# A change to a kernel

A Trainium2 kernel in raw Bass. Each change is traced through the code before it is run; then its result is given, and at the end why.

## The inputs

From the reference program:

~~~python
D_MODEL = 1024
BATCH = 1
SEQ = 1024
DEPTH = 2
SSM_HEADS = 16
SSM_HEAD_DIM = 64
SSM_INNER = SSM_HEADS * SSM_HEAD_DIM
SSM_GROUPS = 2
SSM_STATE = 128
SSM_CONV = 5
SSM_CHUNK = 128
SSM_XBC = SSM_INNER + 2 * SSM_GROUPS * SSM_STATE
POOL_WIDTH = D_MODEL
POOL_WINDOWS = (2, 4, 8, 16)
POOL_GROUP = POOL_WIDTH // len(POOL_WINDOWS)
EVEN_IN = SSM_INNER + SSM_XBC + 2 * SSM_HEADS + POOL_WIDTH
EVEN_MIX = SSM_INNER + POOL_WIDTH
ATT_HEADS = 8
ATT_HEAD_DIM = 64
ATT_BLOCK = 128
REL_BUCKETS = 32
REL_MAX_DIST = 128
FF = 2816
FF_CONV = 3
EPS = 1e-6
N_EVEN = (DEPTH + 1) // 2
N_ODD = DEPTH // 2
kernel_name = 'hybrid_ssd_pool_diffattn_encoder'
~~~

The reference program's inputs, by name, type and shape:

~~~text
x: float32 [1, 1024, 1024]
c: float32 [1, 1024]
norm_g: float32 [2, 4, 1024]
w_ada: float32 [2, 1024, 6144]
b_ada: float32 [2, 6144]
e_w_in: float32 [1, 1024, 3616]
e_conv_w: float32 [1, 5, 1536]
e_conv_b: float32 [1, 1536]
e_dt_bias: float32 [1, 2, 16]
e_a_log: float32 [1, 2, 16]
e_d_skip: float32 [1, 16]
e_ssm_norm: float32 [1, 1024]
e_pool_w: float32 [1, 4, 256, 256]
e_pool_scale: float32 [1, 1024]
e_w_out: float32 [1, 2048, 1024]
o_w_qkv: float32 [1, 1024, 3072]
o_lam_q1: float32 [1, 64]
o_lam_k1: float32 [1, 64]
o_lam_q2: float32 [1, 64]
o_lam_k2: float32 [1, 64]
o_subln: float32 [1, 128]
o_w_o: float32 [1, 1024, 1024]
rel_table: float32 [32, 8]
f_w_up: float32 [2, 1024, 5632]
f_conv_w: float32 [2, 3, 2816]
f_conv_b: float32 [2, 2816]
f_w_down: float32 [2, 2816, 1024]
~~~

## The kernel

This version passes the check below. Parts that the changes do not touch are left out, as marked.

~~~python
from contextlib import ExitStack, contextmanager
import numpy as np
import concourse.bass as bass
from concourse import mybir
P = 128
SEQ = 1024
D = 1024
KT = D // P
CH = SEQ // P
HALF = 512
SSM_HEADS, SSM_HEAD_DIM, SSM_GROUPS, SSM_STATE = 16, 64, 2, 128
HPG = SSM_HEADS // SSM_GROUPS
# ... lines 13 to 27 left out
P_BADA, P_C, P_SSMN, P_PSC, P_SUBLN = 0, 96, 104, 112, 120
# ... lines 29 to 39 left out
    def __init__(self, sem, unit=1):
        self.sem, self.unit, self.n, self.i, self.per = sem, unit, 0, None, 0
    def at(self, back=0):
        v = (self.n - back) * self.unit
        return v if self.i is None else v + self.i * (self.per * self.unit)
# ... lines 45 to 58 left out
def build(nc, io, out, stop="end", dbg=None):
    ctx = ExitStack()
    with ctx:
        base = (nc.sbuf_base + 31) // 32 * 32
        KB = 1024
        def at(name, kb, shape, dt=F32):
            return nc.alloc_sbuf_tensor_at(name, shape, dt, offset=base + int(kb * KB))
        def sem(name):
            return ctx.enter_context(nc.semaphore(name))
# ... lines 68 to 73 left out
        AR = 120
# ... lines 75 to 110 left out
        pG = ctx.enter_context(nc.psum_tensor("psum_gemm", [P, 2, 1024], F32))
        pM = ctx.enter_context(nc.psum_tensor("psum_misc", [P, 2, 1024], F32))
# ... lines 113 to 142 left out
        s_small = sem("dve_small_done")
# ... lines 144 to 159 left out
        def split_hi(act, u0, i=0):
# ... lines 161 to 164 left out
            act.activation(w_hi[:, s], w_raw[:, s], ACT.Copy).then_inc(s_hi, 1)
        def split_lo(dve, u0, i=0):
            s = u0 % 2
            dve.wait_ge(s_hi, u0 + 1 + 2 * i)
            dve.tensor_tensor(w_lo[:, s], w_raw[:, s], w_hi[:, s].bitcast(F32), ALU.subtract).then_inc(s_lo, 1)
        def gemm_tile(pe, u0, ps, nk=KT, cw=P, m=0, rh=None, rl=None, k_wait=None, ks=None):
            s = u0 % 2
            for k in ks or range(nk):
# ... lines 173 to 176 left out
                for n in range(2):
                    o, c = ps[:, n * HALF:(n + 1) * HALF], slice(n * HALF, (n + 1) * HALF)
                    pe.matmul(o, wh, rh[:, k, c], start=(k == 0), stop=False)
                    pe.matmul(o, wh, rl[:, k, c], start=False, stop=False)
                for n in range(2):
                    o, c = ps[:, n * HALF:(n + 1) * HALF], slice(n * HALF, (n + 1) * HALF)
# ... lines 183 to 203 left out
        def o_square_dve(dve, e, k):
# ... lines 205 to 207 left out
            dve.tensor_tensor(sq_sum[:], sq_sum[:], sq[:, k % 2], ALU.add).then_inc(s_addV, 1)
# ... lines 209 to 212 left out
        def add_squares(eng, e, dst, src, added):
            eng.wait_ge(s_sq, KT * e + max(dst, src) + 1)
            eng.tensor_tensor(O[:, dst], O[:, dst], O[:, src], ALU.add).then_inc(added, 1)
        def sums_pe(pe, tile, first=True, last=True):
            for c in range(CH):
                mm = pe.matmul(pM[:, 1, c:c + 1], tile[:, c * P:(c + 1) * P], ones[:, 0:1],
                               start=(first and c == 0), stop=last, skip_group_check=True)
# ... lines 220 to 223 left out
        def rows_pe(pe, e):
            pe.wait_ge(s_rs, e + 1)
            for c in range(CH):
                last = pe.matmul(pM[:, rows_slot(e), c * P:(c + 1) * P], rs[:, c:c + 1].to_broadcast([P, P]), ident[:],
                                 start=True, stop=True)
            last.then_inc(s_R, 1)
        def std_act(act, e):
            act.wait_ge(s_squ, e + 1)
            act.activation(std[:, 0:8], pM[:, 1, 0:8], ACT.Sqrt, bias=eps[:, 0:1], scale=1.0 / D).then_inc(s_std, 1)
# ... lines 233 to 245 left out
        def residual(who, eng, e, g):
# ... lines 247 to 262 left out
            elif who == "dve":
                rstd_dve(eng, e)
                for k in scale_dve(eng, e, O, g):
                    if k not in RES_POOL:
                        eng.wait_ge(s_t1, KT * e + k + 1)
                        eng.tensor_tensor(X[:, k], X[:, k], O[:, k], ALU.add).then_inc(s_resV, 1)
# ... lines 269 to 275 left out
            else:
                for k in RES_POOL:
                    eng.wait_ge(s_t1, KT * e + k + 1)
                    eng.tensor_tensor(X[:, k], X[:, k], O[:, k], ALU.add).then_inc(s_resP, 1)
                    if k == 0 and not last:
                        add_squares(eng, e + 1, 0, 1, s_addP)
        def norm(who, eng, e, src, a, b, between=None):
            between = between or (lambda eng: None)
            n = splits[e]
            def lo(k, done):
# ... lines 286 to 288 left out
                if b and who == "dve":
                    i = eng.scalar_tensor_tensor(Hl[:, k], O[:, k], b(k), Hh[:, k].bitcast(F32), ALU.add, ALU.subtract)
                else:
                    i = eng.tensor_tensor(Hl[:, k], O[:, k], Hh[:, k].bitcast(F32), ALU.subtract)
# ... lines 293 to 296 left out
            elif who == "act":
                std_act(eng, e)
                between(eng)
                for k in range(KT):
# ... lines 301 to 306 left out
                    else:
                        eng.activation(Hh[:, k], O[:, k], ACT.Copy).then_inc(s_nh, 1)
# ... lines 309 to 352 left out
        def ada_dve(dve, b):
            w = ada_src(dve, b)
            n = 7 * (ada_owner(b)[1] - 1)
            for k in range(KT):
# ... lines 357 to 363 left out
                elif k < KT - 1:
                    dve.scalar_tensor_tensor(w[:, 0], w[:, k], c, w[:, 0], ALU.mult, ALU.add).then_inc(s_avc, 1)
                else:
                    dve.scalar_tensor_tensor(ada_r[b % 2][:], w[:, k], c, w[:, 0], ALU.mult, ALU.add).then_inc(s_adaV, 1)
        def ada_pool(pool, b, i=0, per=0):
            w = ada_src(pool, b, i, per)
            n = 3 * (ada_owner(b)[1] - 1) + 3 * per * i
            c = cs_c[:].rearrange("p (k o) -> p k o", o=1).to_broadcast([P, KT, 256])
            pool.tensor_tensor(w, w, c, ALU.mult).then_inc(s_apc, 1)
            pool.wait_ge(s_apc, n + 1)
            pool.tensor_tensor(w[:, 0:4], w[:, 0:4], w[:, 4:8], ALU.add).then_inc(s_apc, 1)
            pool.wait_ge(s_apc, n + 2)
            pool.tensor_tensor(w[:, 0:2], w[:, 0:2], w[:, 2:4], ALU.add).then_inc(s_apc, 1)
# ... lines 377 to 379 left out
            pool.tensor_tensor(ada_r[b % 2][:], w[:, 0], w[:, 1], ALU.add).then_inc(s_adaP, 1)
# ... lines 381 to 415 left out
        def sp_program(sp):
# ... lines 417 to 433 left out
            for n in range(2):
                sp.dma_start(xin[:, :, n * HALF:(n + 1) * HALF],
                             io["x"][0].rearrange("(c p) d -> p c d", p=P)[:, :, n * HALF:(n + 1) * HALF]
# ... lines 437 to 451 left out
            sp.dma_start(edge[:], io["pool_edge"].rearrange("(o g) e -> o g e", o=1).to_broadcast([P, 4, 16])
# ... lines 453 to 511 left out
        def setup_pool(pool):
# ... lines 513 to 525 left out
            pool.wait_ge(s_small, 1)
        PR = (121, 124, 122, 66)
        def setup_pe(pe):
# ... lines 529 to 546 left out
            for n in range(4):
                pe.matmul(pG[0:8, n // 2, (n % 2) * HALF:(n % 2) * HALF + HALF], relt[:], onehot[:, n * HALF:(n + 1) * HALF],
# ... lines 549 to 557 left out
        def setup_dve(dve):
# ... lines 559 to 573 left out
            dve.scalar_tensor_tensor(nlam[:, 0:1], nlam[:, 2:3], -LAM_INIT, nlam[:, 1:2], ALU.add, ALU.subtract
# ... lines 575 to 578 left out
            for n in range(4):
                dve.wait_ge(s_f, n + 2)
                dve.tensor_copy(frow[:, n * HALF:(n + 1) * HALF], pG[0:8, n // 2, (n % 2) * HALF:(n % 2) * HALF + HALF]
# ... lines 582 to 588 left out
        def first_mods_dve(dve):
# ... lines 590 to 598 left out
            dve.tensor_tensor(mods[:, 0:16], pM[:, 1, 512:528], par[:, 0, 0:16], ALU.add).then_inc(s_mods, 1)
            dve.wait_ge(s_mods, 1)
            scale_coef(dve, 0, 0)
            dve.wait_ge(s_small, 1)
        def scale_coef(dve, layer, half):
            m = mods[:, layer * 48 + half * 24 + 8:layer * 48 + half * 24 + 16]
            g = par[:, 1, P_NG + layer * 32 + half * 16:P_NG + layer * 32 + half * 16 + 8]
            dve.scalar_tensor_tensor(coef[:, layer * 4 + half * 2], m, 1.0, g, ALU.add, ALU.mult).then_inc(s_small, 1)
        def gate_coef(dve, layer, half):
            m = mods[:, layer * 48 + half * 24 + 16:layer * 48 + half * 24 + 24]
            g = par[:, 1, P_NG + layer * 32 + half * 16 + 8:P_NG + layer * 32 + half * 16 + 16]
            dve.tensor_tensor(coef[:, layer * 4 + half * 2 + 1], m, g, ALU.mult).then_inc(s_small, 1)
# ... lines 611 to 613 left out
        def inproj_pe(pe):
# ... lines 615 to 618 left out
            def pool_product(n):
                pe.wait_ge(s_pg, 2 * (n + 1))
                g = 3 - n
                for m in range(2):
                    for n in range(2):
# ... lines 624 to 626 left out
                        for k in range(2):
                            last = pe.matmul(pM[:, (q % 3) // 2, (q % 3) % 2 * HALF:(q % 3) % 2 * HALF + HALF],
                                             pool_w[:, 2 * g + k, m * P:(m + 1) * P],
                                             pg[:, k, n * HALF:(n + 1) * HALF], start=(k == 0), stop=(k == 1))
# ... lines 631 to 662 left out
        def inproj_act(act):
            act.wait_ge(s_used, 1)
            act.activation(dt_row[96:128, :], pG[96:128, 0, :], ACT.Copy).then_inc(s_evin[0], 1)
            split_hi(act, 2)
            def yp_evac(q):
# ... lines 668 to 671 left out
                act.activation(ca[:, m, n * HALF:(n + 1) * HALF],
                               pM[:, (q % 3) // 2, (q % 3) % 2 * HALF:(q % 3) % 2 * HALF + HALF], ACT.Copy,
                               scale=par[:, 0, P_PSC + 2 * g + m:P_PSC + 2 * g + m + 1]).then_inc(s_ype, 1)
            act.wait_ge(s_init, 4)
            for j in range(8):
# ... lines 677 to 680 left out
                act.activation(up[:, j % 2, 8:8 + SEQ], pG[:, u % 2], ACT.Copy).then_inc(s_evin[u % 2], 1)
# ... lines 682 to 687 left out
            with act.Fori(0, 6) as i:
                for s in range(2):
                    u = U_XS + s
                    act.wait_ge(s_used, u + 1 + 2 * i)
                    act.activation(cp[:, s, 2:2 + SEQ], pG[:, u % 2], ACT.Copy).then_inc(s_evin[u % 2], 1)
# ... lines 693 to 704 left out
        def inproj_dve(dve):
# ... lines 706 to 715 left out
            for j in range(8):
# ... lines 717 to 729 left out
                dve.scalar_tensor_tensor(pg[:, s], w[:, s, 8:8 + SEQ], 1.0 / POOL_WINDOWS[g],
                                         up[:, s, 8:8 + SEQ], ALU.mult, ALU.subtract).then_inc(s_pg, 1)
# ... lines 732 to 735 left out
            with loop(dve, 6, ((ch, 8),)) as i:
                for s in range(2):
                    u = U_XS + s
                    dve.wait_ge(s_evin[u % 2], u // 2 + 1 + i)
                    for k in range(5):
                        w = par[:, 1, ds(P_CW + k * 12 + s + 2 * i, 1)]
                        o, x_ = ca[:, s], cp[:, s, k:k + SEQ]
                        if k == 0:
                            dve.tensor_scalar(o, x_, w, par[:, 2, ds(P_CB + s + 2 * i, 1)], ALU.mult, ALU.add
                                              ).then_inc(s_cch, 1)
                        else:
                            dve.wait_ge(s_cch, ch.next())
                            dve.scalar_tensor_tensor(o, x_, w, o, ALU.mult, ALU.add
# ... lines 749 to 755 left out
            dve.tensor_tensor(mods[:, 16:96], pM[:, 1, 528:608], par[:, 0, 16:96], ALU.add).then_inc(s_mods, 1)
# ... lines 757 to 762 left out
        def inproj_pool(pool):
# ... lines 764 to 770 left out
            for j in range(8):
# ... lines 772 to 775 left out
                for lv, (src, dst, off, lo, hi) in enumerate(((up, ta, None, 1, 1040), (ta, tb, 1, 2, 1039),
# ... lines 777 to 781 left out
                    pool.tensor_tensor(dst[:, s, lo:hi], src[:, s, l:l + n], src[:, s, r:r + n], ALU.add
# ... lines 783 to 809 left out
        def split_O_act(act, n):
            for k in range(KT):
                if k in (0, LOAD_A):
                    act.wait_ge(s_ypl[k > 0], 16 * (n + 1))
                act.activation(Hh[:, k], O[:, k], ACT.Copy).then_inc(s_oh, 1)
        def split_O_dve(dve, n):
            for k in range(KT):
                dve.wait_ge(s_oh, KT * n + k + 1)
                dve.tensor_tensor(Hl[:, k], O[:, k], Hh[:, k].bitcast(F32), ALU.subtract).then_inc(s_ol, 1)
# ... lines 819 to 832 left out
        def outb_act(act):
            split_O_act(act, 0)
            act.wait_ge(s_ol, KT)
            for j in range(8):
# ... lines 837 to 839 left out
                act.activation(O[:, j % 2], pG[:, j % 2], ACT.Copy).then_inc(s_evb, 1)
# ... lines 841 to 844 left out
                split_lo(dve, U_OUTB + j + 2)
        def outb_pool(pool):
            load_tiles(pool, O, yp_dram)
            for j in range(8):
                pool.wait_ge(s_evb, j + 1)
                pool.dma_start(acc_dram[j], O[:, j % 2]).then_inc(s_accs[j % 2], 16)
            for s in range(2):
                pool.wait_ge(s_accs[s], 64)
        xS = at("x_S", 32, [P, CH, 1024])
        yS = at("y_S", 64, [P, CH, 1024])
        BS = at("B_S", AR + 48, [P, CH, 256])
        Gm = at("G_scores", AR + 56, [P, 2, SEQ])
        tri = at("tri", AR + 64, [P, 2, P])
        mask = at("mask", AR + 65, [P, 2, P])
        maskR = at("mask_r", AR + 66, [P, 2, P], F32R)
        identR = at("ident_r", AR + 67, [P, P], F32R)
        T2 = at("cs_rows", AR + 68, [64, SEQ], F32R)
        csb = at("exp_bias", AR + 72, [P, CH, 32])
        dtT = at("dt_T", AR + 73, [32, SEQ])
        sel = at("sel", AR + 77, [64, 32])
        selR = at("sel_r", AR + 77.25, [64, 32], F32R)
        dskip = at("d_skip", AR + 77.5, [P, 16])
        dtb = at("dt_bias", AR + 77.625, [P, 32])
        alog = at("a_log", AR + 77.75, [P, 32])
        dtS = at("dt_S", AR + 78, [P, CH, 32])
        offE = at("off_decay", AR + 79, [P, CH, 32])
        wS = at("state_weight", AR + 80, [P, CH, 32])
        dec = at("chunk_decay", AR + 81, [P, CH, 32])
        sp_ = at("softplus", AR, [P, 8, 256])
        aS = at("a_S", AR + 8, [P, CH, 32])
        csS = at("cs_S", AR + 9, [P, CH, 32])
        totS = at("tot_S", AR + 10, [P, CH, 32])
        arg = at("exp_args", AR + 11, [P, 2, CH, 32])
        w0 = at("w0", AR + 13, [P, CH, 32])
        E_ = at("decays", AR, [P, 2, 2, SEQ])
        W_ = at("chunk_weights", AR + 16, [P, 2, SEQ])
        xw = at("x_w", AR, [P, 2, 1024])
        tmp = at("off_tmp", AR + 8, [P, 2, 1024])
# ... lines 883 to 889 stand in the diff
                                           sem("cs_rows_lo"))
        s_dif, s_exp, s_M, s_xd, s_y, s_yev = ([sem("diff0"), sem("diff1")], sem("exp_done"), sem("weights_done"),
                                               sem("forward_dt"), sem("y_done"), sem("y_evacuated"))
        s_sum = sem("directions_added")
        s_xw, s_Sp, s_st, s_off, s_tmp, s_yacc = ([sem("xw0"), sem("xw1")], [sem("S0"), sem("S1")],
                                                  [sem("st0"), sem("st1")], [sem("off0"), sem("off1")],
                                                  [sem("offtmp0"), sem("offtmp1")], sem("y_accumulated"))
        s_std2 = [sem("st_decayed0"), sem("st_decayed1")]
        s_yt, s_yz = sem("y_transposed"), sem("y_gated")
        s_acl = sem("acc_loaded")
        s_eva = sem("outa_evacuated")
        NC_CONST = 14
        def ssd1_pool(pool):
            pool.dma_start(dtT[:], dt_dram).then_inc(s_sdl, 16)
            pool.dma_start(dskip[:], io["e_d_skip"].to_broadcast([P, 16])).then_inc(s_sdl, 16)
            pool.dma_start(dtb[:], io["e_dt_bias"].rearrange("a b c -> a (b c)").to_broadcast([P, 32])).then_inc(s_sdl, 16)
            pool.dma_start(alog[:], io["e_a_log"].rearrange("a b c -> a (b c)").to_broadcast([P, 32])).then_inc(s_sdl, 16)
            pool.memset(tri[:], 1.0).then_inc(s_sc, 1)
            pool.memset(mask[:], 0.0).then_inc(s_sc, 1)
            pool.memset(sel[:], 0.0).then_inc(s_sc, 1)
            pool.wait_ge(s_sc, 3)
            for d in range(2):
                pool.affine_select(out=tri[:, d], in_=tri[:, d], compare_op=ALU.is_ge, fill=0.0, base=-d,
                                   pattern=[[1, P]], channel_multiplier=-1).then_inc(s_sc, 1)
            for d, sg in ((0, 1), (1, -1)):
                pool.affine_select(out=mask[:, d], in_=mask[:, d], compare_op=ALU.is_ge, fill=MASKED, base=0,
                                   pattern=[[sg, P]], channel_multiplier=-sg).then_inc(s_sc, 1)
            n = 7
            for half in range(2):
                for d in range(2):
                    pool.wait_ge(s_sc, n)
                    pool.affine_select(out=sel[:, 16 * d:16 * d + 16], in_=sel[:, 16 * d:16 * d + 16],
                                       compare_op=ALU.not_equal, fill=1.0 - 2.0 * d, base=-16 * d - 32 * half,
                                       pattern=[[-1, 16]], channel_multiplier=1).then_inc(s_sc, 1)
                    n += 1
            pool.wait_ge(s_sc, n)
            pool.tensor_copy(maskR[:], mask[:]).then_inc(s_sc, 1)
            pool.tensor_copy(identR[:], ident[:]).then_inc(s_sc, 1)
            pool.tensor_copy(selR[:], sel[:]).then_inc(s_sc, 1)
            assert n + 3 == NC_CONST
            pool.wait_ge(s_sdl, 64)
        def ssd1_pe(pe):
            for c in range(CH):
                s = c % 2
                if c >= 2:
                    pe.wait_ge(s_xsc[s], c // 2)
                for j in range(KT):
                    last = pe.transpose(pG[:, s, j * P:(j + 1) * P], xbc[:, j, c * P:(c + 1) * P], ident[:])
                last.then_inc(s_xst[s], 1)
            for c in range(CH):
                for g in range(2):
                    o = (c % 4) * 256 + g * P
                    last = pe.transpose(pM[:, c // 4, o:o + P], xbc[:, 8 + g, c * P:(c + 1) * P], ident[:])
            last.then_inc(s_bt, 1)
            pe.wait_ge(s_bc, 2)
            for g in range(2):
                for c in range(CH):
                    cc = slice(c * P, (c + 1) * P)
                    last = pe.matmul(pM[:, g, cc], xbc[:, 8 + g, cc], xbc[:, 10 + g, cc], start=True, stop=True)
                last.then_inc(s_bt, 1)
            pe.wait_ge(s_xsc[0], 4)
            pe.wait_ge(s_sdl, 64)
            for c in range(CH):
                last = pe.transpose(pG[:, 0, c * 32:(c + 1) * 32], dtT[:, c * P:(c + 1) * P], ident[0:32, 0:32])
            last.then_inc(s_bt, 1)
        def ssd1_act(act):
            for c in range(0, CH, 2):
                act.wait_ge(s_xst[0], c // 2 + 1)
# ... lines 958 to 964 stand in the diff
                dve.tensor_copy(xS[:, c], pG[:, 1]).then_inc(s_xsc[1], 1)
            dve.wait_ge(s_bt, 1)
            for h in range(2):
                dve.tensor_copy(BS[:, 4 * h:4 * h + 4].rearrange("p c n -> p (c n)"), pM[:, h]).then_inc(s_bc, 1)
        def ssd2_dve(dve):
            n = [0]
            def then(ins):
                ins.then_inc(s_sp, 1)
                n[0] += 1
                dve.wait_ge(s_sp, n[0])
            v, ax, e, d, z, z2, p, r = (sp_[:, k] for k in range(8))
            v3 = v.rearrange("p (c h) -> p c h", c=CH)
            then(dve.tensor_tensor(v3, pG[:, 0, 0:256].rearrange("p (c h) -> p c h", c=CH),
                                   dtb[:].rearrange("p (o h) -> p o h", o=1).to_broadcast([P, CH, 32]), ALU.add))
            then(dve.scalar_tensor_tensor(ax, v, -1.0, v, ALU.mult, ALU.max))
            dve.wait_ge(s_spe, 1)
            then(dve.tensor_scalar(d, e, 2.0, None, ALU.add))
            then(dve.reciprocal(z2, d))
            then(dve.tensor_tensor(z, e, z2, ALU.mult))
            then(dve.tensor_tensor(z2, z, z, ALU.mult))
            then(dve.tensor_scalar(p, z2, 1.0 / 15, None, ALU.mult))
            for k in (13, 11, 9, 7, 5, 3):
                then(dve.scalar_tensor_tensor(p, p, 1.0 / k, z2, ALU.add, ALU.mult))
            then(dve.scalar_tensor_tensor(p, p, 1.0, z, ALU.add, ALU.mult))
            then(dve.tensor_scalar(r, v, 0.0, None, ALU.max))
            then(dve.scalar_tensor_tensor(dtS[:].rearrange("p c h -> p (c h)"), p, 2.0, r, ALU.mult, ALU.add))
            dve.wait_ge(s_spe, 2)
            na = alog[:].rearrange("p (o h) -> p o h", o=1).to_broadcast([P, CH, 32])
            then(dve.scalar_tensor_tensor(aS[:], dtS[:], -1.0, na, ALU.mult, ALU.mult))
            assert n[0] == 17, n
            dve.wait_ge(s_cs2, 1)
            f, b = slice(0, 16), slice(16, 32)
            cf = pM[:, 0, 0:128].rearrange("p (c h) -> p c h", c=CH)
            cb = pM[:, 0, 128:256].rearrange("p (c h) -> p c h", c=CH)
            dve.tensor_copy(csS[:, :, f], cf).then_inc(s_csc, 1)
            dve.tensor_copy(csS[:, :, b], cb).then_inc(s_csc, 1)
            dve.tensor_copy(totS[:].rearrange("p c h -> p (c h)"), pM[:, 0, 512:768]).then_inc(s_csc, 1)
            dve.wait_ge(s_csc, 3)
            dve.tensor_copy(arg[:, 0, :, f], csS[:, :, f]).then_inc(s_csc, 1)
            dve.tensor_tensor(arg[:, 0, :, b], totS[:, :, b], csS[:, :, b], ALU.subtract).then_inc(s_csc, 1)
            dve.tensor_tensor(arg[:, 1, :, f], totS[:, :, f], csS[:, :, f], ALU.subtract).then_inc(s_csc, 1)
# ... lines 1006 to 1011 left out
            dve.tensor_tensor(T2[32:64, :], pG[0:32, 1], T2[0:32, :].bitcast(F32), ALU.subtract).then_inc(s_T2l, 1)
        def ssd2_act(act):
            act.wait_ge(s_sp, 2)
            act.activation(sp_[:, 2], sp_[:, 1], ACT.Exp, scale=-1.0).then_inc(s_spe, 1)
# ... lines 1016 to 1021 left out
            act.activation(T2[0:32, :], pG[0:32, 1], ACT.Copy).then_inc(s_T2h, 1)
# ... lines 1023 to 1031 left out
        def diag_pe(pe):
            def y_of(h):
# ... lines 1034 to 1036 left out
                ps = pM[:, (h % 4) // 2, (h % 2) * HALF:(h % 2) * HALF + HALF]
# ... lines 1038 to 1041 left out
            for h in range(SSM_HEADS):
                for d in range(2):
# ... lines 1044 to 1046 left out
                    for n in range(2):
                        pe.matmul(pG[:, d, n * HALF:(n + 1) * HALF], selR[:, hd:hd + 1].to_broadcast([64, P]),
                                  T2[:, n * HALF:(n + 1) * HALF], start=True, stop=False)
                    for n in range(2):
                        o = pG[:, d, n * HALF:(n + 1) * HALF]
                        last = pe.matmul(o, identR[:], maskR[:, d:d + 1].to_broadcast([P, 4, P]), start=False, stop=True)
# ... lines 1053 to 1069 left out
        def dt_of(d, h):
            return dtS[:, :, 16 * d + h:16 * d + h + 1].to_broadcast([P, CH, P])
# ... lines 1072 to 1076 left out
        def diag_dve(dve):
            def evac(h):
                dve.wait_ge(s_y, h + 1)
                ps = pM[:, (h % 4) // 2, (h % 2) * HALF:(h % 2) * HALF + HALF].rearrange("p (c q) -> p c q", c=CH)
                dve.scalar_tensor_tensor(yS[:, :, h * 64:(h + 1) * 64], xS[:, :, h * 64:(h + 1) * 64],
                                         dskip[:, h:h + 1], ps, ALU.mult, ALU.add).then_inc(s_yev, 1)
            for h in range(SSM_HEADS):
# ... lines 1084 to 1090 left out
                dve.tensor_tensor(E_[:, h % 2, 1], E_[:, h % 2, 1], E_[:, h % 2, 0], ALU.add).then_inc(s_sum, 1)
# ... lines 1092 to 1094 left out
                dve.tensor_tensor(W_[:, h % 2], E_[:, h % 2, 1], Gm[:, h // HPG], ALU.mult).then_inc(s_M, 1)
            for h in range(SSM_HEADS - 3, SSM_HEADS):
                evac(h)
        def heads_of(t, c, d):
            return t[:, c, 16 * d:16 * d + 16].rearrange("p (h o) -> p h o", o=1).to_broadcast([P, 16, 64])
        def as_heads(ap):
            return ap.rearrange("p (h q) -> p h q", h=16)
        def off_pe(pe):
            for t in range(CH):
                for d in range(2):
                    c = t if d == 0 else CH - 1 - t
                    if t >= 1:
# ... lines 1107 to 1109 left out
                        for g in range(2):
                            last = pe.matmul(pM[:, d, g * HALF:(g + 1) * HALF], xbc[:, 10 + g, c * P:(c + 1) * P],
                                             st[:, d, g * HALF:(g + 1) * HALF], start=True, stop=True)
                        last.then_inc(s_off[d], 1)
                    if t < CH - 1:
                        pe.wait_ge(s_xw[d], t + 1)
                        for g in range(2):
                            last = pe.matmul(pG[:, d, g * HALF:(g + 1) * HALF], BS[:, c, g * P:(g + 1) * P],
                                             xw[:, d, g * HALF:(g + 1) * HALF], start=True, stop=True)
                        last.then_inc(s_Sp[d], 1)
        def off_pool(pool):
            n = [0]
            def acc(t, d):
# ... lines 1123 to 1126 left out
                pool.tensor_tensor(yS[:, c], yS[:, c], tmp[:, d], ALU.add).then_inc(s_yacc, 1)
# ... lines 1128 to 1139 left out
        def off_dve(dve):
            for t in range(CH):
                for d in range(2):
# ... lines 1143 to 1149 left out
                    if 1 <= t < CH - 1:
# ... lines 1151 to 1155 left out
                        dve.tensor_tensor(st[:, d], st[:, d], pG[:, d], ALU.add).then_inc(s_st[d], 1)
# ... lines 1157 to 1190 left out
        def outa_dve(dve):
            dve.wait_ge(s_acl, 16)
            for j in range(8):
                dve.wait_ge(s_used, U_OUTA + j + 1)
                dve.tensor_tensor(O[:, j], pG[:, j % 2], acc_in[:, j], ALU.add).then_inc(s_eva, 1)
# ... lines 1196 to 1235 left out
        def ffn_act(act, L, u0):
            def up(t, slot, uu, i):
                n = 22 * L + t
                act.wait_ge(s_used, uu + 1 + 12 * i)
                act.activation(gp[:, 1:1 + SEQ], pG[:, 0], ACT.Copy).then_inc(s_gev, 1)
# ... lines 1241 to 1245 left out
                act.activation(act_h[:, slot], gc[:], ACT.Copy).then_inc(s_ah, 1)
            def nxt(u, i):
                if u < U_END:
# ... lines 1249 to 1251 left out
                    act.activation(w_hi[:, s], w_raw[:, s], ACT.Copy).then_inc(s_hi, 1)
# ... lines 1253 to 1266 left out
        def ffn_dve(dve, L, u0):
            def nxt(u, i):
                if u < U_END:
                    s = u % 2
                    dve.wait_ge(s_hi, u + 1 + 12 * i)
                    dve.tensor_tensor(w_lo[:, s], w_raw[:, s], w_hi[:, s].bitcast(F32), ALU.subtract).then_inc(s_lo, 1)
            def up(t, slot, uu, i):
# ... lines 1274 to 1277 left out
                dve.tensor_scalar(gc[:], gp[:, 0:SEQ], cw[:, ds(P_FCW + t + 4 * i, 1)],
                                  par[:, 2, ds(P_FCB + n + 4 * i, 1)], ALU.mult, ALU.add).then_inc(s_fch, 1)
                dve.wait_ge(s_fch, 2 * n + 1 + 8 * i)
                dve.scalar_tensor_tensor(gc[:], gp[:, 1:1 + SEQ], cw[:, ds(P_FCW + 22 + t + 4 * i, 1)], gc[:],
                                         ALU.mult, ALU.add).then_inc(s_fch, 1)
                dve.wait_ge(s_fch, 2 * n + 2 + 8 * i)
                dve.scalar_tensor_tensor(gc[:], gp[:, 2:2 + SEQ], cw[:, ds(P_FCW + 44 + t + 4 * i, 1)], gc[:],
                                         ALU.mult, ALU.add).then_inc(s_fconv, 1)
                nxt(uu + 2, i)
                dve.wait_ge(s_fsilu, n + 1 + 4 * i)
                dve.wait_ge(s_used, uu + 2 + 12 * i)
                dve.tensor_tensor(gc[:], gc[:], pG[:, 1], ALU.mult).then_inc(s_vev, 1)
                nxt(uu + 3, i)
                dve.wait_ge(s_ah, n + 1 + 4 * i)
                dve.tensor_tensor(act_l[:, slot], gc[:], act_h[:, slot].bitcast(F32), ALU.subtract).then_inc(s_al, 1)
            def down(j, uu, i, cw, base_t, base_dn, squares=False):
                nm = cw // P
                for m in range(nm):
                    t = j * nm + m
                    if m == nm - 1:
                        dve.wait_ge(s_used, uu + 1 + 12 * i)
                    else:
                        dve.wait_ge(s_dn, 26 * L + base_dn + j * (nm - 1) + m + 1 + 4 * i)
                    dve.wait_ge(s_dev[t % 2], 24 * L + (base_t + t) // 2 + 1 + 4 * i)
                    dve.tensor_tensor(O[:, t], O[:, t], pM[:, t % 2], ALU.add).then_inc(s_dev[t % 2], 1)
                    if squares and t >= 2:
                        o_square_dve(dve, 4 + 4 * L, t - 1)
                nxt(uu + 2, i)
            for k in range(KT):
                dve.memset(O[:, k], 0.0).then_inc(s_init, 1)
            dve.memset(gp[:, 0:1], 0.0).then_inc(s_init, 1)
            dve.memset(gp[:, SEQ + 1:SEQ + 2], 0.0).then_inc(s_init, 1)
            dve.wait_ge(s_init, 8 + 10 * (L + 1))
            with dve.Fori(0, 5) as i:
                for t in range(4):
                    up(t, t, u0 + 2 * t, i)
                for j in range(4):
                    down(j, u0 + 8 + j, i, 256, 0, 0)
            for t in range(2):
                up(20 + t, t, u0 + 60 + 2 * t, 0)
            for j in range(2):
                down(j, u0 + 64 + j, 0, 512, 40, 20, True)
            o_square_dve(dve, 4 + 4 * L, KT - 1)
        q_s = at("q_split", AR, [P, 2, SEQ], F32R)
        k_h = at("k_hi", AR + 8, [P, 2, SEQ], F32R)
        k_l = at("k_lo", AR + 16, [P, 2, SEQ], F32R)
        v_t = at("v_T", AR + 24, [P, SEQ])
        v_h = at("v_hi", AR + 28, [P, CH, P], F32R)
        v_l = at("v_lo", AR + 32, [P, CH, P], F32R)
# ... lines 1327 to 1334 stand in the diff
                                              sem("v_hi_done"), sem("v_lo_done"))
        s_qk, s_add, s_nm, s_pe, s_r, s_a1, s_a2 = (sem("scores_done"), sem("bias_added"), sem("max_negated"),
                                                    sem("probs_done"), sem("sums_inverted"), sem("att1"), sem("att2"))
# ... lines 1338 to 1344 stand in the diff
            pe.wait_ge(s_lo, U_ATT + 1)
            gemm_tile(pe, U_ATT, pM[:, 0], rh=Hh, rl=Hl, k_wait=normed(pe, 5)).then_inc(s_used, 1)
        def att_pe(pe, hh, i, last_head=False):
            V = att_vals(hh, i)
            u0 = U_ATT + 3 * hh
            def o_norm(k):
                if k == 3:
                    pe.wait_ge(s_osq, V(1, 1))
                    o_sums_pe(pe, pG[:, 1])
                if k == 7:
                    pe.wait_ge(s_ors, V(1, 1))
                    o_rows_pe(pe, pG[:, 0])
            def scores(b):
                for m in range(2):
                    if b >= 1:
                        pe.wait_ge(s_add, V(16, 2 * b - 1 + m))
                    for n in range(2):
                        for part, kk in ((0, k_h), (1, k_l)):
                            last = pe.matmul(pM[:, m, n * HALF:(n + 1) * HALF], q_s[:, m, b * P:(b + 1) * P],
                                             kk[:, m, n * HALF:(n + 1) * HALF], start=(part == 0), stop=(part == 1))
                    last.then_inc(s_qk, 1)
            def first_scores(k):
                if k == 4:
                    pe.wait_ge(s_ql, V(6, 6))
                    scores(0)
                if k == 7:
                    scores(1)
            def next_k(ks):
                if not last_head:
                    part = gemm_tile(pe, u0 + 3, pM[:, 0], rh=Hh, rl=Hl, ks=ks)
                    if KT - 1 in ks:
                        part.then_inc(s_used, 1)
            for j, ps, hook in ((1, pM[:, 1], o_norm), (2, pG[:, 1], first_scores)):
                pe.wait_ge(s_lo, u0 + j + 1 + 6 * i)
                gemm_tile(pe, u0 + j, ps, rh=Hh, rl=Hl, k_wait=hook).then_inc(s_used, 1)
            pe.wait_ge(s_of, V(1, 1))
            pe.wait_ge(s_vt, V(1, 1))
            for c in range(CH):
                last = pe.transpose(pG[:, 0, c * P:(c + 1) * P], v_t[:, c * P:(c + 1) * P], ident[:])
            last.then_inc(s_vT, 1)
            for b in range(CH):
                if b + 2 < CH:
                    scores(b + 2)
                elif b == CH - 2:
                    pe.wait_ge(s_add, V(16, 15))
                    pe.wait_ge(s_lo, u0 + 4 + 6 * i)
                    next_k(range(0, 3))
                else:
                    next_k(range(3, 4))
                pe.wait_ge(s_a2, V(8, b + 1))
                if b >= 1:
                    pe.wait_ge(s_aTl, V(8, b))
                for c in range(CH):
                    last = pe.transpose(pG[:, 1, c * P:(c + 1) * P], a_[:, c * P:(c + 1) * P], ident[:])
                last.then_inc(s_aT, 1)
                if b == 1:
                    pe.wait_ge(s_vl, V(1, 1))
                if b >= 1:
                    av(pe, b - 1, V)
            next_k(range(4, KT))
            av(pe, CH - 1, V)
        def o_sums_pe(pe, ps):
            for c in range(CH):
                last = pe.matmul(ps[:, c:c + 1], S_[:, 0, 0, c * P:(c + 1) * P], ones[:, 0:1], start=True, stop=True)
            last.then_inc(s_ost, 1)
        def o_rows_pe(pe, ps):
            for c in range(CH):
                last = pe.matmul(ps[:, c * P:(c + 1) * P], sm[:, 1, c:c + 1].to_broadcast([P, P]), ident[:],
                                 start=True, stop=True)
# ... lines 1414 to 1432 stand in the diff
            u0 = U_ATT + 3 * hh
            def nxt(u):
                s = u % 2
                act.wait_ge(s_loaded[s], 16 * (u // 2 + 1) + 48 * i)
                act.wait_ge(s_used, u - 1 + 6 * i)
                act.activation(w_hi[:, s], w_raw[:, s], ACT.Copy).then_inc(s_hi, 1)
            lo, hi = slice(0, 64), slice(64, 128)
            act.wait_ge(s_used, u0 + 1 + 6 * i)
            nxt(u0 + 2)
            for src, dst, m in ((lo, lo, 0), (lo, hi, 0), (hi, hi, 1), (hi, lo, 1)):
                act.activation(k_h[dst, m], pM[src, 0], ACT.Copy).then_inc(s_qh, 1)
            act.wait_ge(s_ost, V(1, 1))
            o_std_act(act, pG[:, 1])
            act.wait_ge(s_used, u0 + 2 + 6 * i)
            act.activation(q_s[lo, 0], pM[lo, 1], ACT.Copy, scale=ATT_DH ** -0.5).then_inc(s_qh, 1)
            act.activation(q_s[hi, 1], pM[hi, 1], ACT.Copy, scale=ATT_DH ** -0.5).then_inc(s_qh, 1)
            nxt(u0 + 3)
            def probs(b):
                act.wait_ge(s_nm, V(8, b + 1))
                for m in range(2):
                    act.activation(S_[:, b % 2, m], S_[:, b % 2, m], ACT.Exp, bias=sm[:, 0, 2 + m:3 + m],
                                   accum_out=sm[:, 0, 4 + m:5 + m]).then_inc(s_pe, 1)
            def split_att(b):
# ... lines 1456 to 1467 stand in the diff
                    probs(b + 1)
                if b == 0:
                    act.wait_ge(s_vT, V(1, 1))
                    act.activation(v_h[:].rearrange("p c e -> p (c e)"), pG[:, 0], ACT.Copy).then_inc(s_vh, 1)
# ... lines 1472 to 1480 stand in the diff
        def att_dve(dve, hh, i):
            V = att_vals(hh, i)
            u0 = U_ATT + 3 * hh
            def nxt(u):
                s = u % 2
                dve.wait_ge(s_hi, u + 1 + 6 * i)
                dve.tensor_tensor(w_lo[:, s], w_raw[:, s], w_hi[:, s].bitcast(F32), ALU.subtract).then_inc(s_lo, 1)
            lo, hi = slice(0, 64), slice(64, 128)
            nxt(u0 + 2)
            for n, (src, dst, m) in enumerate(((lo, lo, 0), (lo, hi, 0), (hi, hi, 1), (hi, lo, 1))):
                dve.wait_ge(s_qh, V(6, (2, 2, 4, 4)[n]))
                dve.tensor_tensor(k_l[dst, m], pM[src, 0], k_h[src, m].bitcast(F32), ALU.subtract).then_inc(s_ql, 1)
            dve.wait_ge(s_ostd, V(1, 1))
            dve.reciprocal(sm[:, 1, 0:8], sm[:, 1, 8:16]).then_inc(s_ors, 1)
            for n, (src, dst, m) in enumerate(((lo, hi, 0), (hi, lo, 1))):
                dve.wait_ge(s_qh, V(6, n + 5))
                dve.scalar_tensor_tensor(q_s[dst, m], pM[src, 1], ATT_DH ** -0.5, q_s[src, m].bitcast(F32),
                                         ALU.mult, ALU.subtract).then_inc(s_ql, 1)
            nxt(u0 + 3)
            def add_bias(b):
                for m in range(2):
                    dve.wait_ge(s_qk, V(16, 2 * b + m + 1))
                    if b == 0 and m == 0:
# ... lines 1504 to 1509 stand in the diff
                                             scalar=-3.0e38, op0=ALU.add, op1=ALU.max, accum_out=sm[:, 0, m:m + 1]
                                             ).then_inc(s_add, 1)
                dve.wait_ge(s_add, V(16, 2 * b + 2))
# ... lines 1513 to 1526 stand in the diff
                if b + 1 < CH:
                    add_bias(b + 1)
                if b == 1:
# ... lines 1530 to 1544 stand in the diff
                pool.wait_ge(s_fs, 32)
            pool.dma_start(strip[:], skew_dram[ds(hh + 2 * i, 1)].rearrange("a p c -> (a p) c")).then_inc(s_strip, 16)
            pool.wait_ge(s_of, V(1, 1))
# ... lines 1548 to 1556 stand in the diff
            o_sums_pe(pe, pM[:, 0])
            pe.wait_ge(s_ors, ATT_HEADS + 1)
            o_rows_pe(pe, pM[:, 1])
            gemm8_pe(pe, U_WO, s_evo, lambda k: pe.wait_ge(s_ol, KT + k + 1))
        def wo_act(act):
            act.wait_ge(s_ost, ATT_HEADS + 1)
            o_std_act(act, pM[:, 0])
            act.wait_ge(s_of, ATT_HEADS + 1)
            split_O_act(act, 2)
            def ready(j):
                act.wait_ge(s_used, U_WO + j + 1)
                split_hi(act, U_WO + j + 2)
                act.wait_ge(s_evo, j + 1)
            o_squares_act(act, 6, ready)
        def wo_dve(dve):
            dve.wait_ge(s_ostd, ATT_HEADS + 1)
            dve.reciprocal(sm[:, 1, 0:8], sm[:, 1, 8:16]).then_inc(s_ors, 1)
            dve.wait_ge(s_oR, ATT_HEADS + 1)
            o_norm_dve(dve, O[:, ATT_HEADS - 1], pM[:, 1])
            split_O_dve(dve, 1)
            dve.wait_ge(s_ol, 2 * KT)
            for j in range(8):
                dve.wait_ge(s_used, U_WO + j + 1)
                dve.tensor_copy(O[:, j], pG[:, j % 2]).then_inc(s_evo, 1)
                split_lo(dve, U_WO + j + 2)
                if j:
                    o_square_dve(dve, 6, j)
        def wo_pool(pool):
            load_tiles(pool, O, o_dram[1:ATT_HEADS], ATT_HEADS - 1)
        ost = at("out_stage", AR, [P, CH, D])
        s_xo, s_xoc, s_out = sem("out_transposed"), sem("out_copied"), sem("out_saved")
        def out_pe(pe):
            for c in range(CH):
                if c >= 2:
                    pe.wait_ge(s_xoc, c - 1)
                for j in range(KT):
                    last = pe.transpose(pG[:, c % 2, j * P:(j + 1) * P], X[:, j, c * P:(c + 1) * P], ident[:])
                last.then_inc(s_xo, 1)
        def out_act(act):
            for c in range(CH):
                act.wait_ge(s_xo, c + 1)
                act.activation(ost[:, c], pG[:, c % 2], ACT.Copy).then_inc(s_xoc, 1)
# ... lines 1599 to 1603 left out
        dumps = {"setup": X, "norm": Hh, "inproj": xbc, "mix0": O, "gate": O, "res0": X, "ffn0": X, "att": v_t, "wo": O}
# ... lines 1605 to 1719 left out
~~~

## The check

Each version is built for the chip and then run in the instruction-level simulator with its race detector on. The run must end, and the outputs must be finite and agree with the reference within bounds. A version can fail by a data race, a semaphore race, a deadlock, NaN or inf, wrong values, a read of memory that it has not written, or a refusal by the build. The simulator fills memory that was never written with NaN and refuses most reads of bytes that still belong to an earlier tile.

## Change 1, to the kernel above

~~~diff
--- before.py
+++ after.py
@@ -883,7 +883,7 @@
         st = at("state", AR + 16, [P, 2, 1024])
         s_sdl, s_sc = sem("ssd_loaded"), sem("ssd_consts")
         s_xst, s_xsc = [sem("xs_T0"), sem("xs_T1")], [sem("xs_copied0"), sem("xs_copied1")]
-        s_bt, s_bc, s_gc = sem("B_transposed"), sem("B_copied"), sem("G_copied")
+        s_bt, s_bc = sem("B_transposed"), sem("B_copied")
         s_sp, s_spe, s_cs2, s_csc = (sem("softplus_steps"), sem("softplus_exp"),
                                                   sem("cumsum_done"), sem("cumsum_copied"))
         s_ex, s_T2h, s_T2l = (sem("decays_exp"), sem("cs_rows_hi"),
@@ -958,7 +958,7 @@
                 act.activation(xS[:, c], pG[:, 0], ACT.Copy).then_inc(s_xsc[0], 1)
             for g in range(2):
                 act.wait_ge(s_bt, g + 2)
-                act.activation(Gm[:, g], pM[:, g], ACT.Copy).then_inc(s_gc, 1)
+                act.activation(Gm[:, g], pM[:, g], ACT.Copy)
         def ssd1_dve(dve):
             for c in range(1, CH, 2):
                 dve.wait_ge(s_xst[1], c // 2 + 1)
@@ -1327,8 +1327,7 @@
         strip = at("bias_strip", AR + 36, [P, STRIP])
         S_ = at("scores", AR + 44, [P, 2, 2, SEQ])
         a_ = at("att", AR + 60, [P, SEQ])
-        aT_h = at("att_T_hi", AR + 64, [P, 2, CH, P], F32R)
-        aT_l = at("att_T_lo", AR + 72, [P, 2, CH, P], F32R)
+        aT = at("att_T", AR + 64, [P, 2, CH, 2, P], F32R)
         sm = at("att_small", MS + 5.25, [P, 2, 16])
         gate = at("wait_holder", MS + 5.375, [P, 16])
         s_qh, s_ql, s_vt, s_vT, s_vh, s_vl = (sem("qk_hi"), sem("qk_lo"), sem("v_copied"), sem("v_transposed"),
@@ -1338,7 +1337,8 @@
         s_aT, s_aTh, s_aTl, s_av = sem("att_transposed"), sem("att_T_hi_done"), sem("att_T_lo_done"), sem("av_done")
         s_on, s_osq, s_ost, s_ors, s_oR, s_of, s_os = (sem("o_copied"), sem("o_squared"), sem("o_sums"), sem("o_rstd"),
                                                        sem("o_rstd_rows"), sem("o_normed"), sem("o_saved"))
-        s_ostd, s_vz = sem("o_std"), sem("v_T_zeroed")
+        s_sm2, s_oc = sem("second_map_scaled"), sem("o_part_copied")
+        s_ostd = sem("o_std")
         def att_vals(hh, i):
             return lambda per, k: per * hh + k + i * (2 * per)
         def att_first_k_pe(pe):
@@ -1414,19 +1414,23 @@
             last.then_inc(s_oR, 1)
         def av(pe, b, V):
             pe.wait_ge(s_aTl, V(8, b + 1))
-            s = b % 2
+            if b >= 4:
+                pe.wait_ge(s_on, V(8, b - 3))
+            s, o = b % 2, pG[:, 0, (b % 4) * 2 * P:(b % 4 + 1) * 2 * P]
             for c in range(CH):
-                o = pG[:, 0, b * P:(b + 1) * P]
-                pe.matmul(o, v_h[:, c], aT_h[:, s, c], start=(c == 0), stop=False)
-                pe.matmul(o, v_h[:, c], aT_l[:, s, c], start=False, stop=False)
-                last = pe.matmul(o, v_l[:, c], aT_h[:, s, c], start=False, stop=(c == CH - 1))
+                if c:
+                    pe.matmul(o[:, 0:P], v_l[:, c - 1], aT[:, s, c - 1, 0], start=False, stop=False,
+                              skip_group_check=True)
+                if c == CH - 1:
+                    pe.matmul(o[:, 0:P], v_l[:, c], aT[:, s, c, 0], start=False, stop=False, skip_group_check=True)
+                last = pe.matmul(o, v_h[:, c], aT[:, s, c], start=(c == 0), stop=(c == CH - 1), skip_group_check=True)
             last.then_inc(s_av, 1)
         def o_std_act(act, ps):
             act.activation(sm[:, 1, 8:16], ps[:, 0:8], ACT.Sqrt, bias=eps[:, 0:1], scale=1.0 / P).then_inc(s_ostd, 1)
         def att_start_dve(dve):
-            dve.memset(v_t[:], 0.0).then_inc(s_vz, 1)
+            dve.memset(v_t[:], 0.0).then_inc(s_small, 1)
         def att_start_act(act):
-            act.wait_ge(s_vz, 1)
+            act.wait_ge(s_small, 9)
             act.activation(S_[:, 0, 0], v_t[:], ACT.Square).then_inc(s_osq, 1)
         def att_act(act, hh, i):
             V = att_vals(hh, i)
@@ -1456,12 +1460,16 @@
                 act.wait_ge(s_aT, V(8, b + 1))
                 if b >= 2:
                     act.wait_ge(s_av, V(8, b - 1))
-                act.activation(aT_h[:, b % 2].rearrange("p c q -> p (c q)"), pG[:, 1], ACT.Copy).then_inc(s_aTh, 1)
+                act.activation(aT[:, b % 2, :, 0], pG[:, 1].rearrange("p (c q) -> p c q", c=CH), ACT.Copy).then_inc(s_aTh, 1)
+            def scale_second(b):
+                act.wait_ge(s_r, V(16, 2 * b + 2))
+                act.activation(S_[:, b % 2, 1], S_[:, b % 2, 1], ACT.Copy, scale=sm[:, 0, 8:9]).then_inc(s_sm2, 1)
             probs(0)
             act.wait_ge(s_used, u0 + 3 + 6 * i)
             act.wait_ge(s_os, V(16, 16))
             act.activation(v_t[:], pG[:, 1], ACT.Copy).then_inc(s_vt, 1)
             for b in range(CH):
+                scale_second(b)
                 if b >= 1:
                     split_att(b - 1)
                 if b + 1 < CH:
@@ -1472,9 +1480,7 @@
                 if b == 1:
                     nxt(u0 + 4)
             split_att(CH - 1)
-            act.wait_ge(s_av, V(8, 8))
-            act.activation(v_t[:], pG[:, 0], ACT.Copy).then_inc(s_on, 1)
-            act.wait_ge(s_on, V(1, 1))
+            act.wait_ge(s_on, V(8, 8))
             act.activation(S_[:, 0, 0], v_t[:], ACT.Square).then_inc(s_osq, 1)
         def o_norm_dve(dve, dst, ps):
             dve.scalar_tensor_tensor(dst, v_t[:], nlam[:, 4:5], ps, ALU.mult, ALU.mult).then_inc(s_of, 1)
@@ -1504,6 +1510,8 @@
                         dve.wait_ge(s_strip, V(16, 16))
                     if b >= 1:
                         dve.wait_ge(s_nm, V(8, b))
+                    if b >= 2 and m == 0:
+                        dve.wait_ge(s_a2, V(8, b - 1))
                     dve.memset(gate[:, 2 * b + m:2 * b + m + 1], 0.0)
                     dve.tensor_tensor_reduce(out=S_[:, b % 2, m], in0=pM[:, m],
                                              in1=strip[:, (CH - 1 - b) * P:(CH - 1 - b) * P + SEQ], scale=1.0,
@@ -1513,14 +1521,23 @@
                 dve.tensor_scalar(sm[:, 0, 2:4], sm[:, 0, 0:2], -1.0, None, ALU.mult).then_inc(s_nm, 1)
             def split_att(b):
                 dve.wait_ge(s_aTh, V(8, b + 1))
-                dve.tensor_tensor(aT_l[:, b % 2].rearrange("p c q -> p (c q)"), pG[:, 1],
-                                  aT_h[:, b % 2].rearrange("p c q -> p (c q)").bitcast(F32), ALU.subtract
-                                  ).then_inc(s_aTl, 1)
+                dve.tensor_tensor(aT[:, b % 2, :, 1], pG[:, 1].rearrange("p (c q) -> p c q", c=CH),
+                                  aT[:, b % 2, :, 0].bitcast(F32), ALU.subtract).then_inc(s_aTl, 1)
+            def o_block(b):
+                dve.wait_ge(s_av, V(8, b + 1))
+                o = pG[:, 0, (b % 4) * 2 * P:(b % 4 + 1) * 2 * P]
+                dve.tensor_copy(v_t[:, b * P:(b + 1) * P], o[:, 0:P]).then_inc(s_oc, 1)
+                dve.wait_ge(s_oc, V(8, b + 1))
+                dve.tensor_tensor(v_t[:, b * P:(b + 1) * P], v_t[:, b * P:(b + 1) * P], o[:, P:2 * P], ALU.add
+                                  ).then_inc(s_on, 1)
             dve.wait_ge(s_oR, V(1, 1))
             o_norm_dve(dve, v_t[:], pG[:, 0])
             add_bias(0)
             for b in range(CH):
                 dve.wait_ge(s_pe, V(16, 2 * b + 2))
+                if b >= 1:
+                    dve.wait_ge(s_a1, V(8, b))
+                    dve.wait_ge(s_sm2, V(8, b))
                 dve.reciprocal(sm[:, 0, 6:8], sm[:, 0, 4:6]).then_inc(s_r, 1)
                 dve.wait_ge(s_r, V(16, 2 * b + 1))
                 dve.tensor_tensor(sm[:, 0, 8:9], sm[:, 0, 7:8], nlam[:, 0:1], ALU.mult).then_inc(s_r, 1)
@@ -1530,15 +1547,15 @@
                     dve.wait_ge(s_vh, V(1, 1))
                     dve.tensor_tensor(v_l[:].rearrange("p c e -> p (c e)"), pG[:, 0],
                                       v_h[:].rearrange("p c e -> p (c e)").bitcast(F32), ALU.subtract).then_inc(s_vl, 1)
-                dve.wait_ge(s_r, V(16, 2 * b + 2))
-                dve.wait_ge(s_a1, V(8, b + 1))
-                dve.scalar_tensor_tensor(a_[:], S_[:, b % 2, 1], sm[:, 0, 8:9], a_[:], ALU.mult, ALU.add
-                                         ).then_inc(s_a2, 1)
                 if b >= 1:
                     split_att(b - 1)
+                if b >= 2:
+                    o_block(b - 2)
                 if b == 2:
                     nxt(u0 + 4)
             split_att(CH - 1)
+            o_block(CH - 2)
+            o_block(CH - 1)
         def att_pool(pool, hh, i):
             V = att_vals(hh, i)
             if hh == 0:
@@ -1548,9 +1565,13 @@
             pool.dma_start(o_dram[ds(hh + 2 * i, 1)].rearrange("a p s -> (a p) s"), v_t[:]).then_inc(s_os, 16)
             for b in range(CH):
                 pool.wait_ge(s_r, V(16, 2 * b + 1))
+                s0 = S_[:, b % 2, 0]
+                pool.tensor_tensor(s0, s0, sm[:, 0, 6:7].to_broadcast([P, SEQ]), ALU.mult).then_inc(s_a1, 1)
+                pool.wait_ge(s_a1, V(8, b + 1))
+                pool.wait_ge(s_sm2, V(8, b + 1))
                 if b >= 1:
                     pool.wait_ge(s_aT, V(8, b))
-                pool.tensor_tensor(a_[:], S_[:, b % 2, 0], sm[:, 0, 6:7].to_broadcast([P, SEQ]), ALU.mult).then_inc(s_a1, 1)
+                pool.tensor_tensor(a_[:], s0, S_[:, b % 2, 1], ALU.add).then_inc(s_a2, 1)
         s_evo = sem("wo_evacuated")
         def wo_pe(pe):
             pe.wait_ge(s_osq, ATT_HEADS + 1)
~~~

### Trace

1. The hunks, in order.
 - `s_gc` goes away, and `Gm` is copied without an increment.
 - `aT_h` and `aT_l` become `aT` [P,2,CH,2,P] at AR+64.
 - `s_vz` goes; `s_sm2` and `s_oc` come.
 - `av` writes 256-column slots of `pG[:, 0]`, chosen by `b % 4`, and waits on `s_on` for b >= 4.
 - The start memset signals `s_small`, and ACT waits for 9.
 - ACT writes `aT[..., 0]`, gains `scale_second`, and loses the final `v_t` copy.
 - `add_bias` gains an `s_a2` wait.
 - DVE writes `aT[..., 1]`, gains `o_block`, waits on `s_a1` and `s_sm2` before the reciprocal, and loses the combine into `a_`.
 - Pool scales map 0 in place and writes `a_` itself.

2. `s_gc`: could a consumer of `Gm` have lost its wait? The diff removes the name and no wait on it, so no printed wait disappears. The first `W_` read of `Gm` is preceded by left-out lines 1084 to 1090. The increment had no waiter among the changed lines, so the ordering is unchanged.

3. Space: `aT` is 2*8*2*128*4 = 16384 bytes, AR+64 to AR+80, exactly the old pair. A slot is 8 KiB. Two semaphores leave and two arrive.

4. `s_small` at 9: is that the right count? Two layers, two halves, one scale and one gate coefficient each make 8, and the memset is the ninth. The calls beyond the first lie in left-out lines. All printed increments come from DVE, so 9 fits with the memset last.

5. Arithmetic of `av`. For c=0, `v_h[0]` times both halves starts 256 columns. For c=1..6, `v_l[c-1]` is added into columns 0:P, then `v_h[c]` into all 256. At c=7, `v_l[6]`, `v_l[7]`, then `v_h[7]` stop. Columns 0:P hold (v_h+v_l)*hi and columns P:2P hold v_h*lo, the same three products as before. The start clears written-bits for the whole bank, but the earlier group there is finished, since PE matmuls complete in order. A 3-D moving operand against a flat output also occurs in the `maskR` matmul. 256 fp32 columns stay inside one bank: slots 0 and 1 are columns 0..511, slots 2 and 3 are 512..1023.

6. Does `S_[:, b%2, 1]` reach Pool scaled once? ACT waits `s_r` 2b+2, scales, and increments `s_sm2` to b+1. Pool waits `s_sm2` b+1 and `s_a1` b+1, then adds into `a_` and increments `s_a2`. PE waits `s_a2` b+1 before the transpose. The Exp-to-Copy dependence on ACT passes through `s_pe` and `s_r`. Overwriting `sm[:, 0, 6:9]` for b waits `s_a1` >= b and `s_sm2` >= b, so both scalar readers are done. `probs(b+1)` rewrites 4:6 after `scale_second(b)`, which waited for the reciprocal.

7. Reuse of `S_`: `add_bias(2)` waits `s_a2` >= 1, so block 0 is consumed; `add_bias(7)` waits 6, so block 5 is. At the head boundary, `o_block(7)` waits `s_av` 8, which follows every transpose and thus every `s_a2`. `a_` is rewritten only after `s_aT` >= b; at b=0 the wait on the new head's `s_r` comes after that chain.

8. Deadlock? At b=0 DVE does the reciprocal, then `add_bias(1)` using scores(1), issued in `first_scores`. ACT scales 0 and runs `probs(1)`; Pool gives `s_a2` 1; PE transposes block 0. At b=4 DVE needs `s_a2` >= 4 for `add_bias(5)`; Pool block 3 needs `s_sm2` 4 and `s_aT` 3, both from earlier trips. `av(4)` needs `s_on` >= 1, given at DVE trip 2. At the tail, `split_att(7)` needs `s_aT` 8, `o_block(6)` needs `s_av` 7, and `o_block(7)` needs 8; `av(7)` needs `s_aTl` 8 and `s_on` 4. No cycle appears.

9. `v_t`: `o_block(0)` overwrites columns 0:128 after `s_av` 1, which is past the PE transposes of `v_t`. Its own read-after-write is guarded by `s_oc`. The Square waits `s_on` 8. The next V copy still waits `s_os`. These are ordered, and each DVE instruction has one PSUM input.

10. PSUM by bank: which engines share a bank of `pG[:, 0]`? Formerly ACT read the `av` outputs there once, after `s_av` 8. Now at DVE trip 2 the order is `split_att(1)`, raising `s_aTl` to 2, then `o_block(0)`, which waits `s_av` >= 1 and reads columns 0:256 of the first bank. On PE, trip 2 transposes and then runs `av(1)`, whose only wait is `s_aTl` >= 2; it writes columns 256:512 of that same bank. Nothing orders `o_block(0)` against `av(1)`.

11. Does the new `s_on` wait close this? It applies only at b >= 4 and asks for b-3: `av(4)` wants `s_on` 1, protecting slot reuse. `av(1)`, `av(3)`, `av(5)` and `av(7)` pair with `o_block(0)`, `(2)`, `(4)` and `(6)`. `av(5)` wants `s_on` 2, not the 5 that `o_block(4)` would give; `av(7)` wants 4, not 7. The odd-to-even pairs, such as `o_block(1)` with `av(2)`, use different banks.

12. Is a real overlap reachable? At early trips eight transposes sit between `s_aTl` and `av(1)`, so the short DVE reads may finish first, by timing only. On the last head `next_k` emits nothing. PE goes from `av(6)` straight to `av(7)`, which waits for `s_aTl` 8. DVE raises 8 in `split_att(7)` and then runs `o_block(6)`, which waits for `s_av` 7. Both start when the same two events are in: PE writes columns 768:1024 while DVE reads 512:768, same bank, all quadrants.

13. The Trainium skill's PSUM page says a TensorE write and a VectorE read in one bank and quadrant at once raise a collision even at disjoint columns, and that the guard must be by bank and quadrant, not by address. The surrounding code keeps to that: in `att_dve` the first `k_l` waits `s_qh` 2 although its data needs only 1, keeping ACT and DVE off the same partitions of one bank.

14. Weighing: values, slots and semaphore counts close. What stays open is the unordered sharing of a bank by `o_block(even)` and `av(odd)`, on every head and tightest at `av(7)` on the last. If the detector judges only overlapping bytes the version would come through. If it judges banks, it should stop at this pair. The forecast is a PSUM bank conflict, with real doubt about the detector's granularity.

Verdict before the run: it fails with a data race (chance of passing: 40 in 100).

### Result

The version failed with a data race.

~~~text
PsumBankConflict: PSUM bank conflict (core 0): PE WRITE(psum_gemm) and the earlier DVE READ(psum_gemm) both use PSUM bank 0, partitions 0-31, and nothing orders them: the earlier instruction is DVE instruction #990 and engine PE is only synchronized with DVE instructions through #988.
Prior Instruction I-11062 : DVE TensorTensor wait:S[o_part_copied]>=R[DVE_tmp_10994] out=[dt.float32@v_T_129_set:[[1024, 128], [1, 128]]] in=[dt.float32@v_T_129_set:[[1024, 128], [1, 128]], dt.float32@psum_gemm_set+128:[[2048, 128], [1, 128]]] op=AluOpType.add  update:S[o_copied]++1
Current Instruction I-4432 :  PE Matmult wait:S[att_T_lo_done]>=R[PE_tmp_4375] out=[dt.float32@psum_gemm_set+256:[[2048, 128], [1, 256]]] in=[dt.float32r@att_T_135_set+2048:[[4096, 128], [1, 256]], dt.float32r@v_hi_130_set:[[1024, 128], [1, 128]]] start_tensor_calc=True stop_tensor_calc=False tile_size=(128, 128) tile_position=(0, 0) 
~~~

## Trying a fix

Step 10 names the pair: `o_block(0)`'s add is DVE #990, reading at +128; `av(1)` writes 256 columns from +256 in bank 0, with PE synchronized through #988. Step 11's wait misses it, and `av(4)` can also meet `o_block(1)`. Alternate blocks need alternate banks.

~~~diff
--- before.py
+++ after.py
@@ -1415,7 +1415,7 @@
         def av(pe, b, V):
             pe.wait_ge(s_aTl, V(8, b + 1))
-            if b >= 4:
-                pe.wait_ge(s_on, V(8, b - 3))
-            s, o = b % 2, pG[:, 0, (b % 4) * 2 * P:(b % 4 + 1) * 2 * P]
+            if b >= 2:
+                pe.wait_ge(s_on, V(8, b - 1))
+            s, o = b % 2, pG[:, 0, (b % 2) * HALF:(b % 2) * HALF + 2 * P]
             for c in range(CH):
                 if c:
@@ -1526,5 +1526,5 @@
             def o_block(b):
                 dve.wait_ge(s_av, V(8, b + 1))
-                o = pG[:, 0, (b % 4) * 2 * P:(b % 4 + 1) * 2 * P]
+                o = pG[:, 0, (b % 2) * HALF:(b % 2) * HALF + 2 * P]
                 dve.tensor_copy(v_t[:, b * P:(b + 1) * P], o[:, 0:P]).then_inc(s_oc, 1)
                 dve.wait_ge(s_oc, V(8, b + 1))
~~~

Block b now owns bank b % 2, so `o_block(b)` and `av(b + 1)` use different banks. `av(b)` waits until `o_block(b - 2)` has finished. DVE issues that block before `split_att(b)`, on which `av(b)` already waits, so no cycle is added, at `av(7)` either. Columns and sums stay as they were, and 256 columns fit one bank. The remaining risk is a second fault later in the attention, hidden by this early stop. Chance of passing: 87 in 100.

The patched version passed the check.

The run confirms that separate banks clear the conflict; the patched version was not run on a chip. The patch cures the fault. The first cause says "`av(4)` can also meet `o_block(1)`", which is false: `av(4)` waits for `s_aTl` 5, and `split_att(4)` follows `o_block(1)` on DVE. For the same reason the `s_on` wait adds no order beyond `s_aTl`. "Columns and sums stay as they were" holds for the columns only within a block's 256: block 1, for example, now starts at column 512 of `pG[:, 0]`, not 256. The patch gives up two of four slots.

## Why change 1 failed

The deciding rule is on the PSUM page of the Trainium skill: guard by bank and quadrant, even for disjoint columns. Before the change, ACT read these outputs once, after `act.wait_ge(s_av, V(8, 8))`, so no `av` of that head was left to write. On a chip an overlap raises `PSUM_COLLISION` and the reader mostly gets wrong data; not run.

The trace in hindsight. Steps 10 to 12 decided it and hold: step 10 on `o_block(0)` against `av(1)`, step 11 on the counts that `s_on` asks for, step 12 on `av(7)` in bank 1 as the tightest pair. The message stops at a bank 0 pair.

The result settles the doubt in step 14: the checker judges by bank, since columns 128 to 255 and 256 to 511 do not overlap. The patched version keeps the other changes, so the `s_small` count of step 4 and the deadlock question of step 8 close in the simulator. Steps 2 and 4 rested partly on left-out lines.

To carry over. When a PSUM result once read after all matmuls is split into slots read while later matmuls run, list which slots share a 2 KiB bank. Check that every matmul write and every read by another engine in the same bank and quadrant are ordered, in one direction or the other, even where their columns differ.
